# A change to a kernel

A Trainium2 kernel in raw Bass. Each change is traced through the code before it is run; then its result is given, and at the end why.

## The inputs

From the reference program:

~~~python
D_MODEL = 1024
BATCH = 1
SEQ = 2048
DEPTH = 1
DEC_BATCH = 1
DEC_SEQ = 32
PAST_LEN = 512
CHUNK = 64
WINDOW = 128
BAND_CHUNKS = WINDOW // CHUNK
CACHE_WIN = min(WINDOW, PAST_LEN)
HEAD_DIM = 64
N_Q_HEADS = 8
N_KV_HEADS = 2
GQA_GROUP = N_Q_HEADS // N_KV_HEADS
ATT_WIDTH = N_Q_HEADS * HEAD_DIM
KV_WIDTH = N_KV_HEADS * HEAD_DIM
ATT_SCALE = HEAD_DIM ** -0.5
RWKV_HEADS = 8
RWKV_HEAD = 64
RWKV_WIDTH = RWKV_HEADS * RWKV_HEAD
DECAY_LORA = 64
AAA_LORA = 64
GATE_LORA = 128
SHIFT_WIDTH = 3 * RWKV_WIDTH + DECAY_LORA + AAA_LORA + GATE_LORA
SHIFT_SPLITS = (RWKV_WIDTH, 2 * RWKV_WIDTH, 3 * RWKV_WIDTH,
                3 * RWKV_WIDTH + DECAY_LORA, 3 * RWKV_WIDTH + DECAY_LORA + AAA_LORA)
N_BRANCH = 2
GATE_WIDTH = N_BRANCH * D_MODEL
OFF_K = ATT_WIDTH
OFF_V = OFF_K + KV_WIDTH
OFF_RW = OFF_V + KV_WIDTH
OFF_GATE = OFF_RW + SHIFT_WIDTH
IN_WIDTH = OFF_GATE + GATE_WIDTH
D_FF = ((8 * D_MODEL + 3 * 256 - 1) // (3 * 256)) * 256
RMS_EPS = 1e-6
def setup_inputs(seed: int = 0) -> dict:
    key = jax.random.key(seed)
    ks = jax.random.split(key, 32)
    f32 = jnp.float32
    L = DEPTH
    nrm = lambda k, shape, scale: jax.random.normal(k, shape, f32) * scale
    return {
        'x_prompt': nrm(ks[0], (BATCH, SEQ, D_MODEL), 1.0),
        'x_sample': nrm(ks[1], (DEC_BATCH, DEC_SEQ, D_MODEL), 1.0),
        'cache_attn_k': nrm(ks[2], (L, DEC_BATCH, CACHE_WIN, N_KV_HEADS, HEAD_DIM), 1.0),
        'cache_attn_v': nrm(ks[3], (L, DEC_BATCH, CACHE_WIN, N_KV_HEADS, HEAD_DIM), 1.0),
        'state_rwkv': nrm(ks[4], (L, DEC_BATCH, RWKV_HEADS, RWKV_HEAD, RWKV_HEAD), 0.5),
        'state_shift': nrm(ks[5], (L, DEC_BATCH, 1, SHIFT_WIDTH), 1.0),
        'norm1_g': 1.0 + nrm(ks[6], (L, D_MODEL), 0.1),
        'w_in': nrm(ks[7], (L, D_MODEL, IN_WIDTH), D_MODEL ** -0.5),
        'attn_sinks': nrm(ks[8], (L, N_Q_HEADS), 1.0),
        'mu_shift': jax.random.uniform(ks[9], (L, SHIFT_WIDTH), f32),
        'w0': -1.0 + nrm(ks[10], (L, RWKV_WIDTH), 0.5),
        'w2': nrm(ks[11], (L, DECAY_LORA, RWKV_WIDTH), 0.5 * DECAY_LORA ** -0.5),
        'a0': nrm(ks[12], (L, RWKV_WIDTH), 0.1),
        'a2': nrm(ks[13], (L, AAA_LORA, RWKV_WIDTH), 0.5 * AAA_LORA ** -0.5),
        'g2': nrm(ks[14], (L, GATE_LORA, RWKV_WIDTH), GATE_LORA ** -0.5),
        'k_k': 1.0 + nrm(ks[15], (L, RWKV_WIDTH), 0.1),
        'k_a': 1.0 + nrm(ks[16], (L, RWKV_WIDTH), 0.1),
        'r_k': nrm(ks[17], (L, RWKV_HEADS, RWKV_HEAD), 0.1),
        'lnx_g': 1.0 + nrm(ks[18], (L, RWKV_WIDTH), 0.1),
        'lnx_b': nrm(ks[19], (L, RWKV_WIDTH), 0.02),
        'w_branch': nrm(ks[20], (L, N_BRANCH, ATT_WIDTH, D_MODEL), ATT_WIDTH ** -0.5),
        'w_out': nrm(ks[21], (L, D_MODEL, D_MODEL), D_MODEL ** -0.5),
        'norm2_g': 1.0 + nrm(ks[22], (L, D_MODEL), 0.1),
        'w_ffn_gate': nrm(ks[23], (L, D_MODEL, D_FF), D_MODEL ** -0.5),
        'w_ffn_up': nrm(ks[24], (L, D_MODEL, D_FF), D_MODEL ** -0.5),
        'w_ffn_down': nrm(ks[25], (L, D_FF, D_MODEL), D_FF ** -0.5),
        'final_norm_g': 1.0 + nrm(ks[26], (D_MODEL,), 0.1),
    }
def setup_inputs(seed=0):
    import zlib
    import numpy as np
    out = dict(_drawn_inputs(seed))
    spreads = {}
    factors = {'attn_sinks': 8.0, 'lnx_b': 8.0}
    for name, (base, spread) in spreads.items():
        noise = np.random.default_rng([zlib.crc32(name.encode()), seed]).standard_normal(out[name].shape)
        drawn = base * np.exp(spread * noise) if base else spread * noise
        out[name] = __import__('jax').numpy.asarray(drawn.astype(out[name].dtype))
    for name, factor in factors.items():
        out[name] = (out[name] * factor).astype(out[name].dtype)
    return out
~~~

## The kernel

This version passes the check below. Parts that the changes do not touch are left out, as marked.

~~~python
import itertools
from contextlib import ExitStack
import concourse.bass as bass
from concourse import mybir
F32 = mybir.dt.float32
F32R = mybir.dt.float32r
ALU = mybir.AluOpType
ACT = mybir.ActivationFunctionType
AX = mybir.AxisListType.X
D = 1024
CH = 64
NSAMP = 32
# ... lines 13 to 25 left out
PW = BT + CH
# ... lines 27 to 41 left out
M_ID, M_ONE, M_LM, M_YD, M_XD, M_HEAD, M_MEAN, NMAT = 0, 1, 2, 3, 4, 5, 6, 7
# ... lines 43 to 46 left out
    own = [(slice(0, BT), slice(CH + b * BT, CH + b * BT + BT))]
    return own + [(slice(BT, MT), slice(0, NSAMP))] if b == NB - 1 else own
def down_order(g, first):
    per = KD // g
# ... lines 51 to 67 left out
    def last(self):
        return self.q[-1]
class Plan:
    def __init__(self):
        self.quanta, self.tiles, self.units, self.start, self.by = [], [], [], {}, {}
# ... lines 73 to 105 left out
        for t in self.tiles:
# ... lines 107 to 110 left out
        self.fresh = [u for u, again in enumerate(self.again) if not again]
        self.piece = [[] for _ in range(2 * len(self.units))]
        for n, (_, p, _) in enumerate(self.quanta):
# ... lines 114 to 116 left out
    def tile(self, stage, b, i):
        t = Tile(stage, b, i, len(self.tiles))
        self.tiles.append(t)
        self.by[stage, b, i] = t
# ... lines 121 to 139 left out
    def ffn(self, b, open_end):
        self.begin("F", b)
        for s, g in enumerate(GROUPS):
            for j in range(g):
                at = [(what, b, sum(GROUPS[:s]) + j, group_unit(s) + 2 * j + i) for i, what in enumerate(("Fg", "Fu"))]
# ... lines 145 to 148 left out
                        self.column(*c)
            if b == NB - 1 and s == len(GROUPS) - 1:
                for f in range(2):
                    self.down(b, s, f)
            elif not (open_end and s == len(GROUPS) - 1):
                self.down(b, s)
    def down(self, b, s, half=None):
        g = GROUPS[s]
        stage = "Fd" if half is None else f"Fd{half}"
        per = KD // g
        for first in range(0, KD, per):
            tiles = [self.tile(stage, b, s * KD + first + d) for d in range(per)]
            if half is not None:
                for t in tiles:
                    t.h, t.half = 1, half
            source = [(group_unit(s) + 2 * g + first + d, g, 0) for d in range(per)]
            self.unit(source, [(tiles[d], g * d + k, k) for d, k in down_order(g, first == 0)])
    def split(self, h):
        return 2 * self.fresh.index(h // 2) + h % 2
    def is_kept(self, h):
        return h >= 0 and not self.again[h // 2] and self.slot[h // 2] is not None
# ... lines 170 to 176 stand in the diff
ENGINES = ("V", "A", "G", "T", "V2", "A2", "G2", "T2")
def steps(engine, first, sample):
    chs = (0,) if sample else (0, 1)
    def each(*names):
        return [f"{n}{c}" for c in chs for n in names]
    def by(*names):
        return [f"{n}{c}" for n in names for c in chs]
    if engine == "V":
        s = by("mx") + ["mx2"] + by("sub") + ["msk"] * (first or sample) + ["sk"]
        s += ["ksl", "n1", "zp"] + ["lwm"] * sample + ["scan", "sum", "den", "rec", "pn", "kt1", "kt2"] + ["ktm"] * sample
        s += ["bb"] + ["bbm"] * sample
# ... lines 188 to 199 stand in the diff
        c = chs[-1]
# ... lines 201 to 207 stand in the diff
        return ["kk", "cm", "kkn", "bo1", "bo2", "pt10", "yoE0", "yoO0", "lb"]
    if engine == "G2":
        return ["rwl"]
# ... lines 211 to 217 stand in the diff
        self.sample, self.first = g == NB * NPAIR, g == 0
        self.chs = (0,) if self.sample else (0, 1)
        self.n = len(self.chs)
        self.w = CH * self.n
        self.c0 = BT if self.sample else g % NPAIR * 128
        self.k0 = KS if self.sample else self.c0
        self.names = {e: steps(e, self.first, self.sample) for e in ENGINES}
        self.base = {e: before.all(e) if before else 0 for e in ENGINES}
        self.before = before
        self.when = {}
    def at(self, engine, name):
        return self.base[engine] + (self.names[engine].index(name) + 1)
    def all(self, engine):
        return self.base[engine] + len(self.names[engine])
    def has(self, visit):
        return not (self.sample and visit in ("Q1", "SA1", "DO1"))
    def t(self, visit, part=0.0):
        a, z = self.when[visit]
        return a + part * (z - a)
class Order:
    def __init__(self, pair, engine):
# ... lines 239 to 244 left out
def pairs_of(plan):
# ... lines 246 to 248 left out
    for b in range(NB):
        own = [p for p in pairs if p.b == b]
# ... lines 251 to 254 left out
        for p, after in zip(own, own[1:] + [None]):
# ... lines 256 to 262 left out
        at, open_ = start, {}
        for w, both in slots:
            if int(at) != int(at + 0.004):
                at += 0.005
            for i, (p, v, tail) in enumerate(both):
# ... lines 268 to 274 left out
def run(*streams):
    heads = []
    for i, s in enumerate(streams):
# ... lines 278 to 288 left out
def half_rows(par):
    return slice(64 * par, 64 * par + 64)
def home(c, par):
    return half_rows(par ^ c)
def away(c, par):
    return half_rows(1 - (par ^ c))
def hybrid_layer(nc, x, w, col, mats, loras, kv_cache, st_in, shift_in,
# ... lines 296 to 302 left out
    with ExitStack() as ctx:
# ... lines 304 to 311 left out
        def place(name, shape, at, dt=F32):
# ... lines 313 to 335 left out
        ath = place("ath", [128, 4, PW], at_q, F32R)
# ... lines 337 to 347 left out
        mat = new("mat", [128, M_HEAD, 128])
# ... lines 349 to 362 left out
        lm = [new(f"lm{c}", [128, 2, 4, 128]) for c in range(2)]
# ... lines 364 to 366 left out
        yd, yo, xd, pt, zl = ([new(f"{n}{c}", [128, 4, CH]) for c in range(2)] for n in ("yd", "yo", "xd", "pt", "zl"))
        assert cursor[0] <= nc.sbuf_usable_end, cursor[0]
        xy = [place(f"xy{c}", [128, 2, 4, CH], at_s + (0, 5)[c] * 2048) for c in range(2)]
        xy4 = [place(f"xyb{c}", [128, 2, 4, CH], at_s + (4, 1)[c] * 2048) for c in range(2)]
        ptb = place("ptb", [128, 4, CH], at_s + 2 * 2048)
        pts = [[pt[0]] * 6, [ptb, pt[1]] * 3]
# ... lines 373 to 386 left out
        nsum, nrs, nt0 = (place(n, [128, MT], at_b + 8192 + i * 4 * MT) for i, n in enumerate(("nsum", "nrs", "nt0")))
        e2, nt1 = (place(n, [128, MT], at_rw + (12 + i) * 4 * PW) for i, n in enumerate(("e2", "nt1")))
        nt = [nt0, nt1]
        assert at_b + 8192 + 12 * MT <= cursor[0], (at_b + 8192 + 12 * MT, cursor[0])
        PS = ctx.enter_context(nc.psum_tensor("PS", [128, 8, 512], F32))
# ... lines 392 to 396 left out
        evac = {"V": sem("dve_evac"), "A": sem("act_evac")}
# ... lines 398 to 411 left out
        V, A, G, Tn = sem("dve_front"), sem("act_front"), sem("pool_front"), sem("pe_front")
        V2, A2, G2, T2 = sem("dve_tail"), sem("act_tail"), sem("pool_tail"), sem("pe_tail")
# ... lines 414 to 447 left out
        def mrep(m, n, p0=0, p1=128, c0=0, c1=128):
            return mat[p0:p1, m, c0:c1].unsqueeze(1).to_broadcast([p1 - p0, n, c1 - c0])
# ... lines 450 to 505 left out
        def _(sp):
# ... lines 507 to 568 left out
            def gates_in():
                for b in range(NB):
                    T = width(b)
                    for d, k in itertools.product(range(KD), range(2)):
                        if d < 2:
                            yield Q["B", b] + 0.1 + 0.2 * d + 0.1 * k
                            if d == k == 0:
                                p = last_pair(b)
                                for s, e in ((V2, "V2"), (A2, "A2"), (G2, "G2"), (T2, "T2")):
                                    sp.wait_ge(s, p.all(e))
# ... lines 579 to 599 left out
            def small():
# ... lines 601 to 606 left out
                sp.dma_start(mat[:], mats[:, 0:M_HEAD]).then_inc(ld, 16)
# ... lines 608 to 610 left out
                for par in range(2):
                    sp.dma_start(sinks[half_rows(1 - par), 1, :], col[half_rows(par), cols]).then_inc(ld, 16)
# ... lines 613 to 616 left out
                t = tile("A", NB - 1, NRW + 5)
# ... lines 618 to 640 left out
        def _(pe):
            def product():
                for n, (t, p, k) in enumerate(plan.quanta):
# ... lines 644 to 652 left out
                    if first and t.n >= 3:
                        pe.wait_ge(*freed(plan.tiles[t.n - 3]))
                        for before in plan.tiles[t.n - 2:t.n]:
                            if before.spread != t.spread:
                                pe.wait_ge(*freed(before))
# ... lines 658 to 674 left out
                    elif t.stage == "Br":
                        mv = (rwh, rwl)
                        if t.i == 0 and first:
                            pe.wait_ge(A2, last_pair(b).all("A2"))
                            pe.wait_ge(G2, last_pair(b).all("G2"))
# ... lines 680 to 695 left out
            def norm_sum(b, s, one):
                if b < NB - 1:
                    return pe.matmul(PS[:, one, 0:BT], mat[:, M_ONE], s[:, 0:BT], start=True, stop=True)
                for f in range(2):
                    mm = pe.matmul(PS[:, 6 + f, 0:HT], mat[:, M_ONE], s[:, f * HT:f * HT + HT], start=True, stop=True)
                return mm
            def norms1():
                for u, b in enumerate(USES):
# ... lines 704 to 711 left out
            def norms2():
                for m, (what, b) in enumerate(SUMS):
# ... lines 714 to 718 left out
                    if what[1:]:
                        pe.matmul(PS[:, 6 + int(what[1]), 0:HT], mat[:, M_ONE], accn[:, share(what, b)],
# ... lines 721 to 726 left out
            def tiles(c, src, dst, bank_, col_, lhs, rhs, j):
                for par in range(2):
                    r = src(c, par)
                    mm = pe.matmul(PS[dst(c, par), bank_, col_ + CH * j:col_ + CH * j + CH],
                                   lhs(r, j, par), rhs(r, j, par), start=True, stop=True)
                return mm
            def of(t):
                return lambda r, j, par: t[r, j, :]
            def part(t, k):
                return lambda r, j, par: t[r, k, j, :]
            def own(c, par):
                return half_rows(par)
            def other(c, par):
                return half_rows(1 - par)
            def last(c):
                return f"{c}" if c == 0 else f"O{c}"
# ... lines 743 to 748 left out
            def front(pr):
                step = Order(pr, "T")
                W, n, b, prev = pr.w, pr.n, pr.b, pr.before
                def flat(t):
                    return t[:].rearrange("p a w -> p (a w)")[:, 0:4 * W]
                def xsl(plane, r=slice(0, 128), a=0, z=None):
                    return rw[r, plane, pr.c0 + a:pr.c0 + (W if z is None else z)]
                yield pr.t("S")
                if prev:
                    pe.wait_ge(V, prev.all("V"))
                    pe.wait_ge(A, prev.at("A", "gc"))
                    pe.wait_ge(A2, prev.at("A2", "o10"))
                pe.wait_ge(*freed(tile("A", b, NRW + 5)))
                if b == NB - 1:
                    pe.wait_ge(*freed(tile("G", b, 2 * KD - 1)))
                for j in range(4):
                    for c in pr.chs:
                        for kv in range(2):
                            r = half_rows(kv)
                            mm = pe.matmul(PS[home(c, kv), 3 + c, 128 * j:128 * j + 128], q[r, j, pr.c0 + CH * c:pr.c0 + CH * c + CH],
# ... lines 769 to 771 left out
                for c in pr.chs:
                    mm = pe.transpose(PS[:, 5, 128 * c:128 * c + 128], kvp[:, 1, pr.k0 + CH * c:pr.k0 + CH * c + 128], mat[:, M_ID])
# ... lines 774 to 798 left out
                for c in pr.chs:
                    for j in range(4):
                        mm = pe.transpose(PS[:, 3 + c, 128 * j:128 * j + 128], sm[:, c, j, :], mat[:, M_ID])
                step("ptr")
                mm.then_inc(Tn, 1)
                yield pr.t("PV")
                pe.wait_ge(A, pr.at("A", f"ptr{pr.chs[-1]}"))
                for c in pr.chs:
                    for kv in range(2):
                        r = half_rows(kv)
                        out = PS[r, 5, 256 * c:256 * c + 256].rearrange("p (a w) -> p a w", a=4)
                        mm = pe.matmul(out, vtk[:, c, kv], ptk[:, c, :, home(c, kv)], start=True, stop=True)
# ... lines 811 to 813 left out
                for j in range(4):
                    for c in pr.chs:
                        mm = tiles(c, own, home, 3 + c, 0, lambda r, j, par: ra[r, j * n + c, 1, :],
# ... lines 817 to 819 left out
                def by_tokens(c):
                    for j in range(4):
                        l = bkk[:, j * n + c].rearrange("p a w -> p (a w)")
                        mm = pe.transpose(PS[:, 3, 128 * j:128 * j + 128], l, mat[:, M_ID])
# ... lines 824 to 826 left out
                pe.wait_ge(V, pr.at("V", f"xd{pr.chs[-1]}"))
                pe.wait_ge(A, pr.at("A", "ath"))
# ... lines 829 to 831 left out
                for c in pr.chs:
                    for j in range(4):
                        for par in range(2):
                            r, x_ = half_rows(par), j * n + c
# ... lines 836 to 838 left out
                    step(f"lm{c}")
# ... lines 840 to 842 left out
                for j in range(4):
                    for c in pr.chs:
                        tiles(c, home, own, 5 + 2 * c, 0, of(yd[c]), of(xe[c]), j)
                for j in range(4):
                    for c in pr.chs:
                        mm = tiles(c, home, own, 5 + 2 * c, 256, of(xe[c]), of(yd[c]), j)
                        if j == 3:
                            step(f"s1_{c}")
# ... lines 851 to 853 left out
                step("bo")
                head_sum(3, 4 * W, zzh, ccl).then_inc(Tn, 1)
                yield pr.t("S2")
                for c in pr.chs:
                    pe.wait_ge(V, pr.at("V", f"lmO{c}"))
                    pe.wait_ge(A, pr.at("A", f"xy2{c}"))
                    if c == 0:
                        pe.wait_ge(G, pr.at("G", "pt10"))
                for j in range(4):
                    for c in pr.chs:
                        tiles(c, own, home, 4 + 2 * c, 0, part(xy[c], 1), part(xy[c], 0), j)
                for j in range(4):
                    for c in pr.chs:
                        tiles(c, own, home, 4 + 2 * c, 256, part(xy[c], 0), part(xy[c], 1), j)
                for j in range(4):
                    for c in pr.chs:
                        mm = tiles(c, own, home, 5 + 2 * c, 0, part(xy[c], 0), of(pts[c][0]), j)
                        if j == 3:
                            step(f"s2_{c}")
                            mm.then_inc(Tn, 1)
                yield pr.t("S3")
                for c in pr.chs:
                    pe.wait_ge(V, pr.at("V", "pt2" + last(c)))
                    pe.wait_ge(A, pr.at("A", f"xy4{c}"))
                for j in range(4):
                    for c in pr.chs:
                        tiles(c, home, own, 4 + 2 * c, 0, part(xy4[c], 1), part(xy4[c], 0), j)
                for j in range(4):
                    for c in pr.chs:
                        mm = tiles(c, home, own, 5 + 2 * c, 0, part(xy4[c], 0), of(pts[c][1]), j)
                        if j == 3:
                            step(f"s3_{c}")
                            mm.then_inc(Tn, 1)
# ... lines 887 to 896 stand in the diff
                for j in range(4):
                    for c in pr.chs:
                        mm = tiles(c, own, away, 3 + 2 * c, 0, lambda r, j, par: xsl(8 + j, r, CH * c, CH * c + CH),
                                   lambda r, j, par: mat[r, M_ID, r], j)
# ... lines 901 to 918 stand in the diff
                    for c in pr.chs:
                        mm = tiles(c, away, own, 4 + 2 * c, 0, lambda r, j, par: lm[c][r, par, j, CH:128],
                                   lambda r, j, par: sv[c][r, j, par, :], j)
                        if j == 3:
                            step(f"lv{c}")
                            mm.then_inc(Tn, 1)
                for j in range(4):
                    for c in pr.chs:
                        tiles(c, own, home, 5 + 2 * c, 0, of(yd[c]), of(yo[c]), j)
                for j in range(4):
                    for c in pr.chs:
                        mm = tiles(c, own, home, 5 + 2 * c, 256, of(yo[c]), of(yd[c]), j)
                        if j == 3:
                            step(f"s6_{c}")
                            mm.then_inc(Tn, 1)
                by_tokens(0)
                yield pr.t("S7")
                for c in pr.chs:
                    pe.wait_ge(A, pr.at("A", f"zl{c}"))
                for j in range(4):
                    for c in pr.chs:
                        tiles(c, home, own, 4 + 2 * c, 0, part(xy[c], 0), part(xy[c], 1), j)
                for j in range(4):
                    for c in pr.chs:
                        mm = tiles(c, home, own, 5 + 2 * c, 0, part(xy[c], 1), of(pts[c][3]), j)
                        if j == 3:
                            step(f"s7_{c}")
                            mm.then_inc(Tn, 1)
                if n > 1:
                    pe.wait_ge(A, pr.at("A", "tok0"))
                    by_tokens(1)
                yield pr.t("S8")
                for c in pr.chs:
                    pe.wait_ge(V, pr.at("V", "rr" + last(c)))
                    pe.wait_ge(A, pr.at("A", f"h{c}"))
                if pr.sample:
# ... lines 955 to 959 left out
                for j in range(4):
                    first = tiles(0, own, home, 7, 0, lambda r, j, par: ra[r, j * n, 1, :], of(st), j)
                    mm = tiles(0, own, away, 5, 0, of(st), lambda r, j, par: ra[r, j * n, 0, :], j)
                step("q00")
                first.then_inc(Tn, 1)
                step("o10")
                mm.then_inc(Tn, 1)
                for j in range(4):
                    for c in pr.chs:
                        mm = tiles(c, own, home, 4 + 2 * c, 0, of(xd[c]), of(pts[c][4]), j)
                        if j == 3:
                            step(f"s8_{c}")
# ... lines 972 to 979 left out
            def tail(pr):
                step = Order(pr, "T2")
                W, n, prev = pr.w, pr.n, pr.before
# ... lines 983 to 985 left out
                for c in pr.chs:
                    if c:
                        yield pr.t("Q1")
                        pe.wait_ge(V2, pr.at("V2", "oO0"))
                        for j in range(4):
                            first = tiles(c, own, home, b1_, 0, lambda r, j, par: ra[r, j * n + c, 1, :], of(st), j)
                            mm = tiles(c, own, away, b0_, 0, of(st), lambda r, j, par: ra[r, j * n + c, 0, :], j)
# ... lines 993 to 998 left out
                    pe.wait_ge(V, pr.at("V", "tt" + last(pr.chs[-1])))
                    for j in range(4):
                        mm = tiles(c, home, home, b1_, 0, of(pts[c][5]), of(yo[c]), j)
# ... lines 1002 to 1005 left out
                    for j in range(4):
                        for par in range(2):
                            mm = pe.matmul(PS[half_rows(par), b1_, CH * j:CH * j + CH], tk[c][:, j, par, :],
# ... lines 1009 to 1012 left out
                    for j in range(4):
                        for par in range(2):
                            mm = pe.matmul(PS[half_rows(1 - par), b0_, CH * j:CH * j + CH], sv[c][:, j, par, :],
                                           lm[c][:, par, j, 0:CH], start=True, stop=True)
# ... lines 1017 to 1029 left out
        def _(act):
# ... lines 1031 to 1039 left out
            def rounding():
                for h in (2 * u + i for u in plan.fresh for i in range(2)):
# ... lines 1042 to 1049 left out
                    act.activation(wh[h % 4][:], src, ACT.Copy).then_inc(hi_done, 1)
            def shifted():
                for b in range(NB):
                    for i in range(NRW):
                        t = tile("A", b, i)
# ... lines 1055 to 1063 left out
                        act.activation(view(rw[:, i, 0:T], b), product_, ACT.Copy, scale=omu[:, i:i + 1]).then_inc(xs_a, 1)
                        if b >= 2 and i == 0:
                            act.wait_ge(lmu, b - 1)
                        act.activation(lead[b % 2][:, i:i + 1], last, ACT.Copy).then_inc(xs_a, 1)
                        if b == NB - 1:
                            act.activation(shs[:, i:i + 1], PS[:, bank(t) + 1, HT - 1:HT], ACT.Copy).then_inc(xs_a, 1)
                    yield tile("A", b, NRW - 1).last + 4.2
                    act.wait_ge(*freed(tile("A", b, NRW - 1)))
# ... lines 1072 to 1088 left out
            def merged():
                for b in range(NB):
                    T = width(b)
                    for d in range(KD):
                        yield tile("Br", b, d).last + 3.2
                        act.wait_ge(m_sum, b * KD + d + 1)
                        act.activation(mh[b][:, d, 0:T], acc[:, 0:T], ACT.Copy).then_inc(m_hi, 1)
            def ffn():
                for b in range(NB):
                    T = width(b)
                    for j in range(NFF):
# ... lines 1100 to 1117 left out
                        k = j - sum(g for i, g in enumerate(GROUPS) if sum(GROUPS[:i + 1]) <= j)
                        act.activation(fh[b][:, k, 0:T], acc[:, 0:T], ACT.Copy).then_inc(f_hi, 1)
                        if b == NB - 1 and j == NFF - 1:
                            log_table()
            def raw_first():
                for k in range(KD):
                    yield n1_tag(0, k, "rawhi")
                    act.wait_ge(xin_ld[k], loads(0))
                    act.activation(mh[0][:, k, :], xin[:, k, 0:BT], ACT.Copy, scale=cst[:, C_N1 + k:C_N1 + k + 1]).then_inc(raw_hi, 1)
            def norm1():
                for u, b in enumerate(USES):
                    bb = min(b, NB - 1)
                    T = width(bb)
                    for k in range(KD):
                        if b == NB:
# ... lines 1133 to 1135 left out
                            act.activation(hh[bb][:, k, 0:T], xlast[:, k, 0:T], ACT.Copy,
# ... lines 1137 to 1144 left out
                        if k == 0 and 0 < b < NB:
                            p = last_pair(b - 1)
                            for s, e in ((V2, "V2"), (A2, "A2"), (G2, "G2"), (T2, "T2")):
                                act.wait_ge(s, p.all(e))
# ... lines 1149 to 1154 left out
                    if b == 0:
                        act.wait_ge(ld, LDALL)
                        act.activation(head[:], q[:, 0, 0:128], ACT.Copy).then_inc(head_in, 1)
# ... lines 1158 to 1162 left out
                    for k in range(KD) if b < NB else ():
# ... lines 1164 to 1167 left out
                        act.activation(hh[bb][:, k, 0:T], nt[k % 2][:, 0:T], ACT.Copy).then_inc(h_hi, 1)
            def norm2(which):
                sq = [acc, e1]
                for m in which:
# ... lines 1172 to 1178 left out
                                act.wait_ge(*freed(tile("A", 0, NRAW - 1)))
# ... lines 1180 to 1206 left out
                    for k in range(KD) if what[0] != "F" else ():
# ... lines 1208 to 1210 left out
                        act.activation(hh[b][:, k, own], ring[k % 7][:, own], ACT.Copy).then_inc(h_hi, 1)
# ... lines 1212 to 1217 left out
            def front(pr):
# ... lines 1219 to 1222 left out
                def go(name, out, in_, func, **kw):
                    step(name)
                    act.activation(out, in_, func, **kw).then_inc(A, 1)
                yield pr.t("S", 0.3)
                act.wait_ge(G, pr.at("G", "kk"))
                go("ksq", v4(pp), v4(kk), ACT.Square)
                yield pr.t("S", 0.5)
                act.wait_ge(Tn, pr.at("T", "vt"))
                go("vt", vtk[:, 0:n], PS[:, 5, 0:128 * n].rearrange("p (c k w) -> p c k w", c=n, k=2), ACT.Copy)
                act.wait_ge(A, pr.at("A", "ksq"))
                go("ksh", v4(cch), v4(pp), ACT.Copy)
                yield pr.t("ZA", 0.3)
                for name, bank_, out, half0 in (("z", 5, zz, hw0), ("a", 3, aa, ha0)):
                    act.wait_ge(Tn, pr.at("T", name))
                    for j in range(4):
                        tanh_table()
                        go(f"{name}{j}", v4(out)[:, W * j:W * j + W], PS[:, bank_, W * j:W * j + W], ACT.Tanh,
                           scale=0.5, bias=half0[:, j:j + 1])
                yield pr.t("KG", 0.12)
                act.wait_ge(V, pr.at("V", "msk" if pr.sample or pr.first else f"sub{pr.chs[-1]}"))
                go("ex", sm[:, 0:n], sm[:, 0:n], ACT.Exp)
                act.wait_ge(V, pr.at("V", "sk"))
                go("es", mxs[:, 1, 0:4 * n], mxs[:, 1, 0:4 * n], ACT.Exp)
# ... lines 1246 to 1248 left out
                go("n2", v4(pp), v4(pp), ACT.Ln, scale=2.0 ** 20)
                act.wait_ge(A, pr.at("A", "n2"))
                go("n3", v4(pp), v4(pp), ACT.Exp, scale=-0.5, bias=bias[:, 2:3])
                yield pr.t("KG", 0.6)
                act.wait_ge(G, pr.at("G", "cm"))
                go("pm", v4(zz), v4(zz), ACT.Exp, scale=-0.5 * EXPM05)
                act.wait_ge(G, pr.at("G", "kkn"))
                go("p", v4(pp), v4(cc), ACT.Exp, scale=-0.5 * EXPM05)
                go("ip", v4(ip), v4(cc), ACT.Exp, scale=0.5 * EXPM05)
                yield pr.t("PTR", 0.3)
                act.wait_ge(Tn, pr.at("T", "ptr"))
                act.wait_ge(V, pr.at("V", "at"))
                for c in pr.chs:
                    go(f"ptr{c}", ptk[:, c].rearrange("p a w -> p (a w)"), PS[:, 3 + c, :], ACT.Copy)
                yield pr.t("PV", 0.2)
                act.wait_ge(Tn, pr.at("T", "pv"))
                go("ath", ath[:, :, pr.c0:pr.c0 + W].rearrange("p a (c w) -> p a c w", c=n),
                   PS[:, 5, 0:256 * n].rearrange("p (c a w) -> p a c w", c=n, a=4), ACT.Copy)
                yield pr.t("PV", 0.5)
                act.wait_ge(G, pr.at("G", "bo2"))
                go("bh", v4(zzh), v4(cc), ACT.Copy)
                def flat2(t):
                    return t[:].rearrange("p k a w -> p (k a w)")
                def fl_(t):
                    return t[:].rearrange("p a w -> p (a w)")
                def copies(name, st_, out, bank_, width_):
                    for c in pr.chs:
                        act.wait_ge(Tn, pr.at("T", f"{st_}{c}"))
                        go(f"{name}{c}", out(c), PS[:, bank_ + 2 * c, 0:width_], ACT.Copy)
                def by_tokens(c):
                    act.wait_ge(Tn, pr.at("T", f"tok{c}"))
                    go(f"tok{c}", tk[c][:].rearrange("p a k w -> p (a k w)"), PS[:, 3, :], ACT.Copy)
                yield pr.t("S1", 0.4)
                act.wait_ge(Tn, pr.at("T", f"s1_{pr.chs[-1]}"))
# ... lines 1283 to 1294 stand in the diff
                by_tokens(0)
                yield pr.t("S7", 0.4)
                copies("h", "s7_", lambda c: fl_(xd[c]), 4, 256)
                if n > 1:
                    by_tokens(1)
                yield pr.t("S8", 0.4)
                act.wait_ge(Tn, pr.at("T", "g"))
                go("gc", gg[:, 0:n], PS[:, 3, 0:4 * W].rearrange("p (a c w) -> p c a w", a=4, c=n), ACT.Copy, scale=0.5)
                step.end()
            def tail(pr):
                step = Order(pr, "A2")
                W = pr.w
                def fl(t):
                    return t[:].rearrange("p a w -> p (a w)")[:, 0:4 * W]
                def v4(t):
                    return fl(t).rearrange("p (a w) -> p a w", a=4)
                def go(name, out, in_, func, **kw):
                    step(name)
                    act.activation(out, in_, func, **kw).then_inc(A2, 1)
                for c in pr.chs:
                    if c == 0:
                        yield pr.t("S8", 0.6)
                        act.wait_ge(Tn, pr.at("T", f"s8_{pr.chs[-1]}"))
# ... lines 1318 to 1320 left out
                    go(f"o1{c}", v4(op)[:, :, CH * c:CH * c + CH],
                       PS[:, 6 if c else 5, 0:256].rearrange("p (a w) -> p a w", a=4), ACT.Copy)
                yield pr.t("MEAN", 0.45)
                act.wait_ge(V2, pr.at("V2", "oc"))
                go("vh", fl(yoh), fl(op), ACT.Square)
# ... lines 1326 to 1328 left out
                go("v1", fl(oo), PS[:, 7, 0:4 * W], ACT.Ln, bias=bias[:, 1:2], scale=1.0 / 64)
                act.wait_ge(A2, pr.at("A2", "v1"))
                go("v2", fl(oo), fl(oo), ACT.Exp, scale=-0.5)
                yield pr.t("VAR", 1.95)
                act.wait_ge(V2, pr.at("V2", "gate"))
                go("rwh", rwh[:, :, pr.c0:pr.c0 + W], v4(op), ACT.Copy)
# ... lines 1335 to 1340 left out
        def _(pool):
            def leads():
                for b in range(NB):
                    yield Q["A", b] + 2.2
                    if b:
# ... lines 1346 to 1349 left out
                        pool.wait_ge(T2, last_pair(b - 1).all("T2"))
# ... lines 1351 to 1359 left out
            def front(pr):
# ... lines 1361 to 1366 left out
                def tt_(name, out, a, bb_, op):
                    step(name)
                    pool.tensor_tensor(out, a, bb_, op).then_inc(G, 1)
                def xs(first):
                    return rw[:, first:first + 4, pr.c0:pr.c0 + W]
# ... lines 1372 to 1386 left out
                pool.wait_ge(V, pr.at("V", "ktm" if pr.sample else "kt2"))
# ... lines 1388 to 1391 left out
                tt_("pt10", pts[0][0][:], yd[0][:], mrep(M_XD, 4, c0=64, c1=128), ALU.add)
                own("pt10")
                pool.wait_ge(V, pr.at("V", "lmO0"))
                for par, name in enumerate(("yoE0", "yoO0")):
                    r = home(0, par)
                    tt_(name, yo[0][r], lm[0][r, par, :, CH:128], mrep(M_YD, 4, r.start, r.stop, 64, 128), ALU.mult)
                    own(name)
                pool.wait_ge(V, pr.at("V", "bv"))
                if pr.before:
                    pool.wait_ge(V2, pr.before.at("V2", "ob"))
                tt_("lb", v4(bon), v4(kt), cv(cst, C_LB, 4, W), ALU.add)
                step.end()
            def tail(pr):
                step = Order(pr, "G2")
# ... lines 1406 to 1410 left out
                pool.tensor_tensor(rwl[:, :, pr.c0:pr.c0 + W], out, rwh[:, :, pr.c0:pr.c0 + W], ALU.subtract).then_inc(G2, 1)
# ... lines 1412 to 1415 left out
        def _(dve):
# ... lines 1417 to 1435 left out
            def ffn_rest():
                for b in range(NB):
                    T = width(b)
                    for j in range(NFF):
# ... lines 1440 to 1442 left out
                        k = j - sum(g for i, g in enumerate(GROUPS) if sum(GROUPS[:i + 1]) <= j)
# ... lines 1444 to 1452 left out
            def norm2_rest():
                for m, (what, b) in enumerate(SUMS):
# ... lines 1455 to 1462 left out
                        t = tile("A", b, i)
# ... lines 1464 to 1497 left out
                        t = tile("A", b, NRW + i)
# ... lines 1499 to 1502 left out
                            dve.tensor_copy(view(q[:, i, 0:T], b), psv(t)).then_inc(evac["V"], 1)
# ... lines 1504 to 1507 left out
                            dve.tensor_copy(kvp[:, i - 4, CH:KS], psv(t)).then_inc(evac["V"], 1)
# ... lines 1509 to 1577 left out
                            dve.sem_inc(evac["V"], 1)
# ... lines 1579 to 1596 left out
                dve.tensor_tensor(view(e1[:, 0:T], b), psv(t), r, ALU.mult).then_inc(evac["V"], 1)
# ... lines 1598 to 1607 left out
                dve.tensor_tensor(view(acc[:, 0:T], b), psv(u), r, ALU.mult).then_inc(evac["V"], 1)
# ... lines 1609 to 1677 left out
            def front(pr):
# ... lines 1679 to 1682 left out
                def fl_(t):
                    return t[:].rearrange("p a w -> p (a w)")[:, 0:4 * W]
                def v4(t):
                    return fl_(t).rearrange("p (a w) -> p a w", a=4)
                def v8(t):
                    return fl_(t).rearrange("p (a w) -> p a w", w=CH)
                def xs(first):
                    return rw[:, first:first + 4, pr.c0:pr.c0 + W]
# ... lines 1691 to 1694 left out
                def tt_(name, out, a, bb_, op):
                    step(name)
                    dve.tensor_tensor(out, a, bb_, op).then_inc(V, 1)
# ... lines 1698 to 1712 left out
                for c in pr.chs:
                    lo, hi = (0, CH + NSAMP) if pr.sample else (CH, 128) if pr.first and c == 0 else (0, 128)
# ... lines 1715 to 1722 left out
                if pr.first or pr.sample:
                    own(f"sub{pr.chs[-1]}")
                    step("msk")
                    lo, hi = (CH + NSAMP, 128) if pr.sample else (0, CH)
# ... lines 1727 to 1730 left out
                if pr.before:
                    dve.wait_ge(G, pr.before.at("G", "lb"))
                tt_("ksl", fl_(ktl), fl_(pp), fl_(cch), ALU.subtract)
                yield pr.t("KG", 0.1)
                dve.wait_ge(Tn, pr.at("T", "kn"))
                ts_("n1", fl_(pp), ps(4), 1e-24, ALU.max)
                dve.wait_ge(A, pr.at("A", "z3"))
                ts_("zp", fl_(zz), fl_(zz), 1.0, ALU.add)
                vm = vmask[:].unsqueeze(1).to_broadcast([128, 4, CH])
                own("zp")
                if pr.sample:
# ... lines 1742 to 1744 left out
                dve.tensor_tensor_scan(fl_(cc), scanm[:].rearrange("p a w -> p (a w)")[:, 0:4 * W], fl_(zz), 0.0,
# ... lines 1746 to 1763 left out
                if pr.sample:
# ... lines 1765 to 1768 left out
                stt_("bb", fl_(aa), fl_(aa), 1.0, fl_(kk), ALU.add, ALU.mult)
                if pr.sample:
# ... lines 1771 to 1774 left out
                if pr.before:
                    dve.wait_ge(T2, pr.before.at("T2", f"o1{pr.before.chs[-1]}"))
                own("bbm" if pr.sample else "bb")
# ... lines 1778 to 1788 left out
                for par in range(2):
                    yield pr.t("PTR", 0.4 + 0.4 * par)
                    r = half_rows(par)
                    dve.wait_ge(Tn, pr.at("T", "ptr"))
                    tt_("bt" + "EO"[par], slots(r, par), both(aa, r), both(ip, r), ALU.mult)
                for par in range(2):
                    yield pr.t("PV", 0.12 + 0.13 * par)
                    r = half_rows(par)
                    tt_("kt" + "EO"[par], slots(r, 1 - par), both(kt, r), both(ip, r), ALU.mult)
                yield pr.t("PV", 0.4)
                dve.wait_ge(A, pr.at("A", "ath"))
                tt_("atl", atl[:, :, pr.c0:pr.c0 + W].rearrange("p a (c w) -> p a c w", c=n),
                    PS[:, 5, 0:256 * n].rearrange("p (c a w) -> p a c w", c=n, a=4),
                    ath[:, :, pr.c0:pr.c0 + W].rearrange("p a (c w) -> p a c w", c=n), ALU.subtract)
                def q8(bank_, r=slice(0, 128), c0=0, width_=CH):
                    return PS[r, bank_, c0:c0 + 4 * width_].rearrange("p (a w) -> p a w", a=4)
                yield pr.t("PV", 0.45)
                if pr.before:
                    dve.wait_ge(V2, pr.before.at("V2", f"st2{pr.before.chs[-1]}"))
# ... lines 1808 to 1811 left out
                for c in pr.chs:
                    tt_(f"xd{c}", xe[c][:], q8(3 + c), mrep(M_XD, 4, c0=0, c1=64), ALU.mult)
                yield pr.t("LM", 0.2)
                if pr.before:
                    dve.wait_ge(V2, pr.before.at("V2", "on"))
                def masked(c, par):
                    tt_("lm" + "EO"[par] + str(c), lm[c][:, par], q4(5 + 2 * c - par, 128), mrep(M_LM, 4), ALU.mult)
                for c in pr.chs:
                    dve.wait_ge(Tn, pr.at("T", f"lm{c}"))
                    masked(c, 0)
                    for par, name in enumerate(("E", "O")):
                        r = home(c, par)
                        tt_(f"yd{name}{c}", yd[c][r], q4(5 + 2 * c - par, 128)[r, :, CH:128],
                            mrep(M_YD, 4, r.start, r.stop, 0, 64), ALU.mult)
                if n > 1:
                    own("ydO1")
                    for par, name in enumerate(("E", "O")):
                        r = home(1, par)
                        tt_(f"pt1{name}1", pts[1][0][half_rows(par)], yd[1][r], mrep(M_XD, 4, r.start, r.stop, 64, 128), ALU.add)
                yield pr.t("LM", 0.8)
                if pr.before:
                    dve.wait_ge(V2, pr.before.at("V2", "gate"))
# ... lines 1834 to 1836 left out
                dve.wait_ge(A, pr.at("A", "bh"))
                tt_("bl", fl_(ccl), fl_(cc), fl_(zzh), ALU.subtract)
                yield pr.t("S1", 0.5)
                if n > 1:
                    own("lmO1")
                    for par, name in enumerate(("E", "O")):
                        r = home(1, par)
                        tt_(f"yo{name}1", yo[1][half_rows(par)], lm[1][r, par, :, CH:128],
                            mrep(M_YD, 4, r.start, r.stop, 64, 128), ALU.mult)
                def grow(name, st_, bank_, k, src, dst):
                    for c in pr.chs:
                        dve.wait_ge(Tn, pr.at("T", f"{st_}{c}"))
                        if c == 0:
                            tt_(f"{name}{c}", pts[c][k][:], pts[c][k - 1][:], q8(bank_), ALU.add)
                            continue
                        for par, what in enumerate(("E", "O")):
                            r = dst(c, par)
                            tt_(f"{name}{what}{c}", pts[c][k][r], pts[c][k - 1][src(c, par)], q8(bank_ + 2, r), ALU.add)
                yield pr.t("S2", 0.4)
                grow("pt2", "s2_", 5, 1, away, home)
                yield pr.t("S2", 0.75)
                dve.wait_ge(Tn, pr.at("T", "bo"))
# ... lines 1859 to 1867 stand in the diff
                        r = away(c, par)
                        step(f"sv{name}{c}")
                        dve.tensor_copy(sv[c][r, :, par, :], q8(3 + 2 * c, r)).then_inc(V, 1)
                yield pr.t("S7", 0.4)
                grow("rr", "s7_", 5, 4, home, away)
                yield pr.t("S8", 0.4)
                grow("tt", "s8_", 4, 5, away, home)
                step.end()
            def tail(pr):
                step = Order(pr, "V2")
                W, n = pr.w, pr.n
                def own(name):
                    dve.wait_ge(V2, pr.at("V2", name))
                def fl_(t):
                    return t[:].rearrange("p a w -> p (a w)")[:, 0:4 * W]
                def v4(t):
                    return fl_(t).rearrange("p (a w) -> p a w", a=4)
                def by_chunk(t):
                    return fl_(t).rearrange("p (a c w) -> p c a w", a=4, c=n)
                def q8(bank_, r=slice(0, 128)):
                    return PS[r, bank_, 0:4 * CH].rearrange("p (a w) -> p a w", a=4)
                def tt_(name, out, a, bb_, op0):
                    step(name)
                    dve.tensor_tensor(out, a, bb_, op0).then_inc(V2, 1)
                b0_, b1_ = 6, 7
                def state(c):
                    dve.wait_ge(T2, pr.at("T2", f"ds{c}"))
                    tt_(f"st1{c}", st[:], st[:], q8(b1_), ALU.add)
# ... lines 1896 to 1898 left out
                def output(c):
                    dve.wait_ge(T2, pr.at("T2", f"o2{c}"))
                    for par, name in enumerate(("E", "O")):
                        r, there = half_rows(par), half_rows(1 - par)
                        tt_(f"o{name}{c}", v4(oo)[r, :, CH * c:CH * c + CH], v4(op)[away(c, par), :, CH * c:CH * c + CH],
                            q8(b0_, there), ALU.add)
                for c in pr.chs:
                    yield pr.t("Q1" if c else "S8", 0.25)
                    dve.wait_ge(*((T2, pr.at("T2", "q01")) if c else (Tn, pr.at("T", "q00"))))
                    dve.wait_ge(A, pr.at("A", f"zl{c}"))
                    if c == 0:
                        tt_("x0", yo[0][:], zl[0][:], q8(b1_), ALU.add)
                    for par, name in enumerate(("xE1", "xO1")) if c else ():
                        r = home(1, par)
                        tt_(name, yo[1][r], zl[1][half_rows(par)], q8(b1_, r), ALU.add)
                    yield pr.t(f"SA{c}", 0.25)
                    dve.wait_ge(T2, pr.at("T2", f"sa{c}"))
                    for par, name in enumerate(("E", "O")):
                        r = home(c, par)
                        step(f"sa{name}{c}")
                        dve.tensor_copy(sv[c][r, :, par, :], q8(b1_, r)).then_inc(V2, 1)
# ... lines 1920 to 1925 left out
                dve.scalar_tensor_tensor(out=fl_(op), in0=PS[:, b0_, 0:4 * W], scalar=-1.0 / 64, in1=fl_(oo),
                                         op0=ALU.mult, op1=ALU.add).then_inc(V2, 1)
                own("oc")
                tt_("sq", fl_(oo), fl_(op), fl_(op), ALU.mult)
# ... lines 1930 to 1932 left out
                tt_("vl", fl_(ool), fl_(oo), fl_(yoh), ALU.subtract)
                yield pr.t("VAR", 0.5)
                dve.wait_ge(A2, pr.at("A2", "v2"))
                tt_("on", fl_(op), fl_(op), fl_(oo), ALU.mult)
# ... lines 1937 to 1941 left out
                tt_("ob", fl_(op), fl_(op), fl_(bon), ALU.add)
                own("ob")
                dve.wait_ge(A, pr.at("A", "gc"))
# ... lines 1945 to 1965 left out
def kernel(**inputs):
# ... lines 1967 to 1984 left out
    both = np.concatenate([w_branch[0][q_rows], w_branch[1]])
# ... lines 1986 to 2009 left out
    mats[:, M_ID] = p == f
# ... lines 2011 to 2015 left out
    mats[:, M_XD] = np.where(f < 64, (s // 16 == t // 16) & (s > t), s == t)
# ... lines 2017 to 2044 left out
~~~

## The check

Each version is built for the chip and then run in the instruction-level simulator with its race detector on. The run must end, and the outputs must be finite and agree with the reference within bounds. A version can fail by a data race, a semaphore race, a deadlock, NaN or inf, wrong values, a read of memory that it has not written, or a refusal by the build. The simulator fills memory that was never written with NaN and refuses most reads of bytes that still belong to an earlier tile.

## Change 1, to the kernel above

~~~diff
--- before.py
+++ after.py
@@ -170,7 +170,7 @@
     def rounded(self, h):
         return self.piece[h - 4][-1] + 2.0 if h >= 4 else (-88.0, -87.0, -84.6, -84.2)[h]
 FRONT = (("S", 1.8), ("ZA", 1.5), ("KG", 13.0), ("PTR", 3.0), ("PV", 3.0), ("LM", 4.5), ("S1", 2.2), ("BO", 1.5), ("S2", 2.5),
-         ("S3", 2.0), ("S4", 1.8), ("S5", 2.0), ("S6", 2.2), ("S7", 2.0), ("S8", 2.0))
+         ("S3", 2.7), ("S4", 2.4), ("S6", 2.2), ("S7", 2.0), ("S8", 2.0))
 MIXED = (("SA0", "S", 2.3), ("DO0", "ZA", 2.2), (None, "KG", 2.0), ("Q1", None, 2.2), ("SA1", None, 2.2),
          (None, "PTR", 2.2), ("DO1", "PV", 2.6), ("MEAN", None, 2.9), ("VAR", None, 1.7))
 LATER = 5
@@ -188,12 +188,12 @@
         s += ["at", "rt", "btE", "btO", "ktE", "ktO", "atl", "pc", "xd0"] + ["xd1"] * (not sample)
         s += each("lmE", "ydE", "ydO") + ["pt1E1", "pt1O1"] * (not sample) + each("lmO") + ["bl"]
         s += ["yoE1", "yoO1"] * (not sample)
-        for n in ("pt2", "pt3", "dt", "rr", "tt"):
+        for n in ("pt2", "pt3", "rr", "tt"):
             s += [f"{n}0"] + ([] if sample else [f"{n}E1", f"{n}O1"])
             if n == "pt2":
                 s += ["bv"]
-            if n == "dt":
-                s += each("svE", "svO")
+            if n == "pt3":
+                s += by("x8") + by("dt") + each("svE", "svO")
         return s
     if engine == "V2":
         s = ["x0", "saE0", "saO0"] + (["st10", "st20", "oE0", "oO0", "xE1", "xO1", "saE1", "saO1"] if not sample else [])
@@ -201,7 +201,7 @@
         return s + [f"oE{c}", f"oO{c}", f"st1{c}", f"st2{c}", "oc", "sq", "vl", "on", "lg", "ob", "gate"]
     if engine == "A":
         s = ["ksq", "vt", "ksh", "z0", "z1", "z2", "z3", "a0", "a1", "a2", "a3", "ex", "es", "n2", "n3", "pm", "p", "ip"]
-        return s + by("ptr") + ["ath", "bh"] + by("xy2", "xy4", "x8", "d", "g", "zl") + ["tok0"] + by("h") + ["tok1"] * (not sample) + ["gc"]
+        return s + by("ptr") + ["ath", "bh"] + by("xy2", "xy4") + ["d0"] + ["dE1", "dO1"] * (not sample) + by("g", "zl") + ["tok0"] + by("h") + ["tok1"] * (not sample) + ["gc"]
     if engine == "A2":
         return each("o1") + ["vh", "v1", "v2", "rwh"]
     if engine == "G":
@@ -211,7 +211,7 @@
     if engine == "T2":
         return ["sa0", "ds0", "o20"] + ["q01", "o11", "sa1", "ds1", "o21"] * (not sample) + ["mean", "var"]
     s = ["s", "vt", "z", "a", "kn", "ptr", "pv", "x"]
-    return s + by("lm", "s1_") + ["bo"] + by("s2_", "s3_", "s4_", "xv", "s5_", "lv", "s6_") + ["tok0"] + by("s7_") + ["tok1"] * (not sample) + ["q00", "o10"] + by("s8_") + ["g"]
+    return s + by("lm", "s1_") + ["bo"] + by("s2_", "s3_", "s4_", "xv", "lv", "s6_") + ["tok0"] + by("s7_") + ["tok1"] * (not sample) + ["q00", "o10"] + by("s8_") + ["g"]
 class Pair:
     def __init__(self, g, b, before):
         self.g, self.b = g, b
@@ -887,10 +887,13 @@
                 yield pr.t("S4")
                 for c in pr.chs:
                     pe.wait_ge(V, pr.at("V", "pt3" + last(c)))
-                    pe.wait_ge(A, pr.at("A", f"x8{c}"))
+                    pe.wait_ge(V, pr.at("V", f"x8{c}"))
                 for j in range(4):
                     for c in pr.chs:
-                        mm = tiles(c, own, home, 4 + 2 * c, 0, of(xd[c]), of(pts[c][2]), j)
+                        tiles(c, own, home, 4 + 2 * c, 0, of(xd[c]), of(pts[c][2]), j)
+                for j in range(4):
+                    for c in pr.chs:
+                        mm = tiles(c, own, home, 7, 256 * c, of(pts[c][2]), of(xd[c]), j)
                         if j == 3:
                             step(f"s4_{c}")
                             mm.then_inc(Tn, 1)
@@ -901,18 +904,9 @@
                         if j == 3:
                             step(f"xv{c}")
                             mm.then_inc(Tn, 1)
-                yield pr.t("S5")
-                for c in pr.chs:
-                    pe.wait_ge(V, pr.at("V", "dt" + last(c)))
-                for j in range(4):
-                    for c in pr.chs:
-                        mm = tiles(c, home, own, 4 + 2 * c, 0, of(pts[c][3]), lambda r, j, par: mat[r, M_ID, r], j)
-                        if j == 3:
-                            step(f"s5_{c}")
-                            mm.then_inc(Tn, 1)
                 yield pr.t("S6")
                 for c in pr.chs:
-                    pe.wait_ge(A, pr.at("A", f"d{c}"))
+                    pe.wait_ge(A, pr.at("A", "d" + last(c)))
                     pe.wait_ge(V, pr.at("V", f"svO{c}"))
                     pe.wait_ge(*((V, pr.at("V", "yoO1")) if c else (G, pr.at("G", "yoO0"))))
                 for j in range(4):
@@ -1283,12 +1277,11 @@
                 copies("xy2", "s1_", lambda c: flat2(xy[c]), 5, 512)
                 yield pr.t("S2", 0.4)
                 copies("xy4", "s2_", lambda c: flat2(xy4[c]), 4, 512)
-                yield pr.t("S3", 0.4)
-                if pr.before:
-                    act.wait_ge(G2, pr.before.all("G2"))
-                copies("x8", "s3_", lambda c: fl_(xd[c]), 4, 256)
-                yield pr.t("S5", 0.4)
-                copies("d", "s5_", lambda c: fl_(yd[c]), 4, 256)
+                yield pr.t("S4", 0.4)
+                act.wait_ge(Tn, pr.at("T", f"s4_{pr.chs[-1]}"))
+                go("d0", fl_(yd[0]), PS[:, 7, 0:256], ACT.Copy)
+                for par, name in enumerate(("dE1", "dO1")) if n > 1 else ():
+                    go(name, yd[1][half_rows(par)].rearrange("p a w -> p (a w)"), PS[home(1, par), 7, 256:512], ACT.Copy)
                 yield pr.t("S6", 0.4)
                 copies("g", "s6_", lambda c: flat2(xy[c]), 5, 512)
                 copies("zl", "lv", lambda c: fl_(zl[c]), 4, 256)
@@ -1859,9 +1852,16 @@
                 tt_("bv", v4(kt), q4(3, W), xs(8), ALU.mult)
                 yield pr.t("S3", 0.4)
                 grow("pt3", "s3_", 5, 2, home, away)
+                if pr.before:
+                    dve.wait_ge(G2, pr.before.all("G2"))
+                for c in pr.chs:
+                    tt_(f"x8{c}", xd[c][:], q8(4 + 2 * c), mrep(M_XD, 4, c0=64, c1=128), ALU.add)
                 yield pr.t("S4", 0.4)
-                grow("dt", "s4_", 4, 3, away, home)
-                yield pr.t("S5", 0.3)
+                for c in pr.chs:
+                    dve.wait_ge(Tn, pr.at("T", f"s4_{c}"))
+                    step(f"dt{c}")
+                    dve.tensor_copy(pts[c][3][:], q8(4 + 2 * c)).then_inc(V, 1)
+                yield pr.t("S4", 0.8)
                 for c in pr.chs:
                     dve.wait_ge(Tn, pr.at("T", f"xv{c}"))
                     for par, name in enumerate(("E", "O")):
~~~

### Trace

1. Inventory, in diff order.
 - FRONT loses visit S5; S3 and S4 grow longer.
 - V names: the split `dt` becomes `x8*`, `dt0`, `dt1`, then `sv*`.
 - A names: `x8*` and `d*` become `d0`, `dE1`, `dO1`. T loses `s5_`.
 - PE S4: the `x8` wait moves to semaphore V. A second product group goes to bank 7, columns `256*c`, with operands swapped. The S5 block goes, and S6 waits on the new `d` names.
 - ACT: the `x8` copies and the G2 wait go. `d` now reads bank 7 into `yd`.
 - DVE: G2 wait, `x8 = PSUM + M_XD[64:128]` into `xd`, and `dt` as a plain copy from banks 4 and 6 into `pts[c][3]`.

2. Algebra. `mats[:, M_XD]` is `s == t` for f >= 64, so xd becomes X8 + I. The first S4 product, xd^T P, is then P + X8^T P, which the old `grow("dt", ...)` produced by an add. The second, P^T(X8 + I), is its transpose, which S5 produced. The values agree apart from fp32 rounding.

3. Halves. S3 writes bank 4+2c at `own`, and x8 stays there. S4 writes at `home`, and a whole-tile dt copy keeps that half, as the old dst did. For d, c=0 has home = own. For c=1, home(1,0) is rows 64-127 and dE1 moves them to rows 0-63; dO1 moves rows 0-63 to 64-127. S6 reads yd at `own`. The halves agree.

4. Name order. V for a full pair: x80, x81, dt0, dt1, svE0, svO0, svE1, svO1, the same as the code loops. A: d0, dE1, dO1, g0, g1, zl0, zl1, also the same. In a sample pair `"d" + last(0)` is d0, and the added `for` runs over `()`. The counts agree.

5. Does xd have another owner when V writes it? The removed `act.wait_ge(G2, pr.before.all("G2"))` is now on DVE before x80. The prior pair's PE reads of xd in s8 were waited for by `tt`. ACT's later writes depend on s4, PE's s4 on x8, and x8 on G2. The lost ACT wait therefore still holds transitively.

6. Is dt safe over P? pts[0][2] and pts[0][3] are both pt[0]. `s4_0` is attached to the j=3 matmul of the second group for c=0, after every c=0 read of P. The Trainium skill's TensorE page states that matmuls complete in program order, so dt0 cannot overtake those reads. For c=1, P is ptb and dt goes to pt[1]. S7 reads pts[c][3]; S6 has waited for `svO{c}`, later than dt on V. `rr` waits for s7, so its read of dt is ordered as well.

7. Bank reuse across engines. S4 overwrites banks 4 and 6 after x8, and bank 7 after `pt3O1`, which read s3 there. xv uses banks 3 and 5. The dt reads of banks 4 and 6 end before lv through svO. ACT reads bank 7 after the last s4, and s6 for c=1 writes it only after dO1. In the sample pair, x80 waits for the prior G2; the previous tail's statistics on bank 7 ended before that. Cross-engine reuse is ordered.

8. Operand legality. x8 has one PSUM input and one SBUF input, both starting at partition 0. dt is an fp32 copy. dE1 and dO1 have 64 partitions starting at 0 or 64, and `[64, 256]` on both sides. Columns 256*c + 64*j end at 512, inside bank 7. Each matmul is its own group with start and stop, so clearing has_written bits loses no sum. No buffer is added.

9. Does TensorE collide with itself in bank 7? The loop is j, then c, then par, with source `own` and destination `home`:
 - j=0, c=0, par=0: source rows 0-63, output partitions 0-63, columns 0-63.
 - j=0, c=0, par=1: source rows 64-127, output 64-127, columns 0-63.
 - j=0, c=1, par=0: source rows 0-63, output 64-127, columns 256-319.
 - j=0, c=1, par=1: source rows 64-127, output 0-63, columns 320 excluded, so 256-319.
 - j=1, c=0, par=0: source rows 0-63, output 0-63, columns 64-127.
 The second and third writes come from different row tiles and meet in bank 7, quadrants 2 and 3. The fourth and fifth meet in quadrants 0 and 1. The pattern repeats through j=3, c=1, columns 448-511. No wait stands between neighbours.

10. Is queue order enough? The Trainium skill's PSUM page says different row tiles may not access one bank at the same time, that software must synchronize them, that two such writes of one tiling mode in one bank × quadrant raise PSUM_COLLISION, and that PSUM is to be guarded by bank × quadrant, not by address. Its TensorE page has matmuls on different tiles starting about 4 ns apart, so they overlap although they finish in order. Each writes 64 columns, above the four at which the error was measured. Disjoint columns do not help.

11. Do the older products share this pattern? s1, s2, s3, s7 and s8 all use `4 + 2*c` or `5 + 2*c`, so c=0 and c=1 use different banks. Within one c, each output half gets one row tile. The first S4 group does the same with banks 4 and 6. q00 and o10 use banks 7 and 5. PV puts both chunks in bank 5 but contracts over the full-height `vtk[:, c, kv]`. Among the printed products, only the new group folds both chunks into one bank with crossing row tiles. In the sample pair c=1 is absent and the pattern is clean, but the first full pair already meets it.

12. Could a cycle come first? V reaches x8 before its s4 wait, PE needs only pt3 and x8, and ACT then needs s4. The prior G2 depends on prior-tail work, and LM already waits for that pair's `gate`. No cycle is visible. The omitted slot builder is not judged.

13. Forecast: algebra, halves and semaphores hold. The fault met first would be the bank conflict in bank 7 between c=0 and c=1 row tiles, from the first non-sample pair on. The remaining doubt is whether the detector models concurrent writes by one engine; without that the values should be right.

Verdict before the run: it fails with a data race (chance of passing: 40 in 100).

### Result

The version failed with a data race.

~~~text
PsumBankConflict: PSUM bank conflict (core 0): PE WRITE(PS) and the earlier PE WRITE(PS) both use PSUM bank 7, partitions 64-95, and nothing orders them: the earlier instruction is PE instruction #839 and engine PE is only synchronized with PE instructions through #812. PSUM collision: two Tensor Engine matmuls from different row tiles (stationary operands at SBUF partitions 64 and 0, tiling mode 64x64) write the same PSUM bank quadrant (partitions 64-127 and 64-127) without ordering. The PE array runs different row tiles of one tiling mode concurrently; on trn2 this is NRT error 1004 (PSUM_COLLISION) at 4 or more fp32 columns per matmul and silently wrong sums at 1-2 columns.
Prior Instruction I-4881 :  PE Matmult out=[dt.float32@PS_set+265728:[[4096, 64], [1, 64]]] in=[dt.float32@xd0_123_set+16384:[[256, 64], [1, 64]], dt.float32@pt0_125_set+16384:[[256, 64], [1, 64]]] start_tensor_calc=True stop_tensor_calc=True tile_size=(64, 64) tile_position=(64, 64) 
Current Instruction I-4882 :  PE Matmult out=[dt.float32@PS_set+265984:[[4096, 64], [1, 64]]] in=[dt.float32@xd1_124_set:[[256, 64], [1, 64]], dt.float32@ptb_133_set:[[256, 64], [1, 64]]] start_tensor_calc=True stop_tensor_calc=True tile_size=(64, 64) tile_position=(0, 64) 
~~~

## Trying a fix

Steps 9 and 10 of the trace already found this fault. PE I-4881 (row tile 64, xd0/pt0, c=0) and I-4882 (row tile 0, xd1/ptb, c=1) both write bank 7, partitions 64-127. Step 9's pairs need one row tile per output half: `own` as destination, with ACT reading there.

~~~diff
--- before.py
+++ after.py
@@ -894,5 +894,5 @@
                 for j in range(4):
                     for c in pr.chs:
-                        mm = tiles(c, own, home, 7, 256 * c, of(pts[c][2]), of(xd[c]), j)
+                        mm = tiles(c, own, own, 7, 256 * c, of(pts[c][2]), of(xd[c]), j)
                         if j == 3:
                             step(f"s4_{c}")
@@ -1282,5 +1282,5 @@
                 go("d0", fl_(yd[0]), PS[:, 7, 0:256], ACT.Copy)
                 for par, name in enumerate(("dE1", "dO1")) if n > 1 else ():
-                    go(name, yd[1][half_rows(par)].rearrange("p a w -> p (a w)"), PS[home(1, par), 7, 256:512], ACT.Copy)
+                    go(name, yd[1][half_rows(par)].rearrange("p a w -> p (a w)"), PS[half_rows(par), 7, 256:512], ACT.Copy)
                 yield pr.t("S6", 0.4)
                 copies("g", "s6_", lambda c: flat2(xy[c]), 5, 512)
~~~

Rows 0-63 now feed only partitions 0-63 of bank 7 and rows 64-127 only 64-127, for both chunks, so no quadrant meets two row tiles. The ACT copies stay within their half, and `yd[1]` receives the same blocks for S6. Columns, names, counts and space are unchanged. Moving the product to bank 4 or 6 would have set ACT against the DVE `dt` reads. The risk is a later fault that the early stop hid, such as an ordering on left-out lines. Chance of passing: 85 in 100.

The patched version passed the check.

The run confirms that the group no longer conflicts in bank 7 and that the moved halves give right values; the patched version was not run on a chip. The patch cures the fault: each quadrant is fed by one row tile within the group. It adds no wait and gives up no part of the change. For c=1 the group's destination and the ACT source moved together; neither hunk was tested alone.

## Why change 1 failed

The Trainium skill's PSUM page decides the case: different row tiles may not write one bank × quadrant at the same time, and software has to keep them apart.

Before the change, the S5 product wrote bank `4 + 2 * c`, so each chunk had its own bank and each output half one row tile.

A chip would be harmed: the page measured error 1004 for such writes at four or more fp32 columns, and these write 64.

The trace in hindsight. Step 9 decided it, and step 10 supplied the rule, including why disjoint columns and in-order completion do not help. The doubt in step 13, whether the detector models concurrent writes by one engine, is settled: it does. The claim there that the values should otherwise be right was not tested on the failing version, since it stopped at the conflict. The patched version keeps the x8 add and the transposed product and passes, which supports step 2. Step 3's account of S6 reading `yd` at `own` also holds; the patch writes d there directly, so the copies no longer cross halves. Step 7's claim that the previous tail's statistics on bank 7 had ended, and the omitted slot builder in step 12, rested partly on left-out lines. The patched run showed no second fault.

To carry over. When a change packs matmul outputs of several chunks into one PSUM bank, list source rows and output partitions of neighbouring matmuls. If two different row tiles of one tiling mode write one quadrant of that bank with no wait or explicit drain between them, disjoint columns and queue order do not protect them.
